# A change to a kernel

A Trainium2 kernel in raw Bass. Each change is traced through the code before it is run; then its result is given, and at the end why.

## The inputs

From the reference program:

~~~python
D_MODEL = 1024
BATCH = 1
SEQ = 256
DEPTH = 2
DEC_BATCH = 8
DEC_SEQ = 4
PAST_LEN = 1024
PAGE_SIZE = 128
N_HEADS_A = 8
HEAD_DIM_A = 64
MOBA_BLOCK = 256
MOBA_TOPK = 3
Q_CHUNK = 16
N_HEADS_R = 4
KEY_DIM_R = 128
VAL_DIM_R = 128
RET_CHUNK = 128
D_FF = 2816
EPS = 1e-6
NEG_INF = -1e30
W_A = N_HEADS_A * HEAD_DIM_A
W_RK = N_HEADS_R * KEY_DIM_R
W_RV = N_HEADS_R * VAL_DIM_R
SPLITS = (W_A, W_A, W_A, W_RK, W_RK, W_RV, W_RV, D_MODEL, D_MODEL)
D_IN = W_A * 3 + W_RK * 2 + W_RV * 2 + D_MODEL * 2
kernel_name = 'moba_retention_macaron_decode_step'
_drawn_inputs = setup_inputs
def setup_inputs(seed: int = 0) -> dict:
    key = jax.random.key(seed)
    ks = jax.random.split(key, 32)
    f32 = jnp.float32
    n_pages = PAST_LEN // PAGE_SIZE
    n_used = DEC_BATCH * n_pages
    n_pool = n_used + max(1, n_used // 4)
    def nrm(k, shape, scale):
        return jax.random.normal(k, shape, f32) * scale
    def gain(k, shape):
        return 1.0 + 0.05 * jax.random.normal(k, shape, f32)
    perm = jax.random.permutation(ks[5], n_pool).astype(jnp.int32)
    return {
        'x_prompt': nrm(ks[0], (BATCH, SEQ, D_MODEL), 1.0),
        'x_sample': nrm(ks[1], (DEC_BATCH, DEC_SEQ, D_MODEL), 1.0),
        'cache_k': nrm(ks[2], (DEPTH, n_pool, PAGE_SIZE, N_HEADS_A, HEAD_DIM_A), 1.0),
        'cache_v': nrm(ks[3], (DEPTH, n_pool, PAGE_SIZE, N_HEADS_A, HEAD_DIM_A), 1.0),
        'state_ret': nrm(ks[4], (DEPTH, DEC_BATCH, N_HEADS_R, KEY_DIM_R, VAL_DIM_R), 1.0),
        'page_table': perm[:n_used].reshape(DEC_BATCH, n_pages),
        'g_ffn1': gain(ks[6], (DEPTH, D_MODEL)),
        'w1_ffn1': nrm(ks[7], (DEPTH, D_MODEL, D_FF), D_MODEL ** -0.5),
        'w3_ffn1': nrm(ks[8], (DEPTH, D_MODEL, D_FF), D_MODEL ** -0.5),
        'w2_ffn1': nrm(ks[9], (DEPTH, D_FF, D_MODEL), D_FF ** -0.5),
        'g_mix': gain(ks[10], (DEPTH, D_MODEL)),
        'w_in': nrm(ks[11], (DEPTH, D_MODEL, D_IN), D_MODEL ** -0.5),
        'g_q': gain(ks[12], (DEPTH, HEAD_DIM_A)),
        'g_k': gain(ks[13], (DEPTH, HEAD_DIM_A)),
        'gn_gain': gain(ks[14], (DEPTH, W_RV)),
        'gn_bias': nrm(ks[15], (DEPTH, W_RV), 0.02),
        'w_pa': nrm(ks[16], (DEPTH, W_A, D_MODEL), W_A ** -0.5),
        'w_pr': nrm(ks[17], (DEPTH, W_RV, D_MODEL), W_RV ** -0.5),
        'w_o': nrm(ks[18], (DEPTH, D_MODEL, D_MODEL), D_MODEL ** -0.5),
        'g_ffn2': gain(ks[19], (DEPTH, D_MODEL)),
        'w1_ffn2': nrm(ks[20], (DEPTH, D_MODEL, D_FF), D_MODEL ** -0.5),
        'w3_ffn2': nrm(ks[21], (DEPTH, D_MODEL, D_FF), D_MODEL ** -0.5),
        'w2_ffn2': nrm(ks[22], (DEPTH, D_FF, D_MODEL), D_FF ** -0.5),
    }
def setup_inputs(seed=0):
    import zlib
    import numpy as np
    out = dict(_drawn_inputs(seed))
    spreads = {}
    factors = {'gn_bias': 6.427, 'g_q': 2.889}
    for name, (base, spread) in spreads.items():
        noise = np.random.default_rng([zlib.crc32(name.encode()), seed]).standard_normal(out[name].shape)
        drawn = base * np.exp(spread * noise) if base else spread * noise
        out[name] = __import__('jax').numpy.asarray(drawn.astype(out[name].dtype))
    for name, factor in factors.items():
        out[name] = (out[name] * factor).astype(out[name].dtype)
    return out
~~~

## The kernel

This version passes the check below. Parts that the changes do not touch are left out, as marked.

~~~python
from contextlib import ExitStack
import math
import numpy as np
import concourse.bass as bass
from concourse import mybir
F32 = mybir.dt.float32
F32R = mybir.dt.float32r
I32 = mybir.dt.int32
ALU = mybir.AluOpType
ACT = mybir.ActivationFunctionType
AX = mybir.AxisListType.X
ds = bass.ds
P = 128
# ... lines 14 to 16 left out
T = SEQ + TS
PAST, PAGE, N_POOL = 1024, 128, 80
N_PAGES = PAST // PAGE
H_A, D_A = 8, 64
# ... lines 21 to 26 left out
CW = 2 * P
# ... lines 28 to 45 left out
ZQ, ZK, ZV, ZQR, ZKR, ZVR, TOK, ZGR, ZGA, ZN = 0, 4, 8, 12, 16, 20, 24, 40, 44, 52
def z_place(m):
    return 2 * m if m < 12 else 2 * m + (ZGR - 24) if m < 18 else ZV + 2 * (m - 18) if m < 20 else ZVR + 2 * (m - 20)
C_SHAPES = (("ident", 128), ("ones", 128), ("heads", 128), ("causal", 384), ("pastb", P), ("pageb", N_PAGES), ("newb", 2 * TS),
# ... lines 50 to 63 left out
def constants():
    c = {n: np.zeros((P, w), np.float64) for n, w in C_SHAPES}
    r = np.arange(P)
    c["ident"][:] = np.eye(P)
    c["ones"][:] = 1.0
    c["heads"][:] = (r[:, None] // D_A) == (r[None, :] // D_A)
# ... lines 70 to 103 left out
    def __init__(self, sem, per_layer, credit=0, step=1):
        self.sem, self.per_layer, self.credit, self.step = sem, per_layer, credit, step
    def after(self, layer, n):
        return (layer * self.per_layer + (n + self.credit)) * self.step
def trunk(nc, x_prompt, x_sample, cache_k, cache_v, state_ret, page_table, g_ffn1, w1_ffn1, w3_ffn1, w2_ffn1,
# ... lines 109 to 111 left out
    with ctx:
        def sb(name, shape, dt=F32):
            return ctx.enter_context(nc.sbuf_tensor(name, shape, dt))
        def signal(name, per_layer=1, credit=0, step=1):
            return Signal(ctx.enter_context(nc.semaphore(name)), per_layer, credit, step)
# ... lines 117 to 119 left out
        h_lo = sb("h_lo", [P, KC, T], F32R)
        w_at = nc.sbuf_base
        w_lo = sb("w_lo", [P, 4, SLAB], F32R)
        raw = nc.alloc_sbuf_tensor_at("raw", [P, 4, SLAB], F32, offset=w_at)
        w_hi = sb("w_hi", [P, 2, SLAB], F32R)
        const = sb("const", [P, C_N])
        gains = sb("gains", [P, DEPTH * GL])
        gain_rows = sb("gain_rows", [DEPTH * GL, P])
        pages = sb("pages", [1, DEC_BATCH * N_PAGES], I32)
        pair_buf = sb("pair_buf", [P, 2, 2, 2, T])
        silu, hid_f = pair_buf[:, 0], pair_buf[:, 1]
        rstd = sb("rstd", [P, T])
        kv = sb("kv", [P, 2, 4, H_A * D_A])
        q_blocks = sb("q_blocks", [P, 4, DEC_BATCH, 32])
        mx = sb("mx", [P, 16])
        small = sb("small", [P, 2, 64])
        attn_s = sb("attn_s", [P, 2 * (PAST + TS)])
        work = sb("work", [P, 2, 2048])
        o_all = sb("o_all", [P, 2, 4, T])
        arena = sb("arena", [P, ZN, T], F32R)
        hid_hi, hid_lo = arena[:, 0:FC], arena[:, FC:2 * FC]
        spare = arena[:, 44:47, :].rearrange("p c t -> p (c t)")[:, 0:5 * P]
# ... lines 142 to 147 stand in the diff
            return nc.alloc_sbuf_tensor_at(name, shape, dt, offset=base + at)
        z = over("z", [P, ZN, T], F32, 0)
# ... lines 150 to 155 stand in the diff
        or_lo = over("or_lo", [P, 4, T], F32R, ZKR * chunk)
        mg_hi = over("mg_hi", [P, KC, T], F32R, TOK * chunk)
        mg_lo = over("mg_lo", [P, KC, T], F32R, (TOK + KC) * chunk)
        stage = over("stage", [P, 3, D_MODEL], F32, 0)
        y_rows = kv[:, :, :, :].rearrange("p s j n -> p (s j n)")[:, 0:3 * D_MODEL].rearrange("p (t d) -> p t d", t=3)
        k_tok = o_all[:, :, :, :].rearrange("p a c t -> p (a c t)")[:, 0:1536].rearrange("p (t n) -> p t n", t=3)
        oT, orT = o_all[:, 0], o_all[:, 1]
        wk = work[:, :, :].rearrange("p a n -> p (a n)")
        squares = wk[:, 0:KC * T].rearrange("p (c t) -> p c t", c=KC)
        pair_flat = pair_buf[:, :, :, :, :].rearrange("p a b c t -> p (a b c t)")
        qk_squares = pair_flat.rearrange("p (c t) -> p c t", c=8)
        squares_r = pair_flat[:, 0:4 * T].rearrange("p (c t) -> p c t", c=4)
        state_p = pair_flat[:, 4 * T:4 * T + 512].rearrange("p (h e) -> p h e", h=H_R)
        o_sample = pair_flat[:, 4 * T + 512:4 * T + 1024]
        inner = [pair_flat[:, n * 448:n * 448 + 384] for n in range(2)]
        inner_s = [pair_flat[0:TS, n * 448 + 384:n * 448 + 416] for n in range(2)]
        read_s = pair_flat[:, 896:1152]
        q_dec = [pair_flat[:, n * 448 + 416:n * 448 + 448] for n in range(2)]
        S = attn_s[:, :].rearrange("p (g k) -> p g k", g=2)
        state = attn_s[:, 0:2048].rearrange("p (a b e) -> p a b e", a=2, b=8)
        kT = work[:, :, :].rearrange("p s (j n) -> p s j n", j=4)
        probT = wk[:, 0:2048].rearrange("p (g n r) -> p g n r", g=2, n=N_PAGES)
# ... lines 178 to 180 left out
        prob_p = [over(f"prob_p{n}", [P, 4, 384], F32, (ZQR * chunk, TOK * chunk + 6144)[n]) for n in range(2)]
        def gain(layer, at):
            row, n = next((row, n) for row, n in G_PARTS if row <= at < row + n)
            col = DEPTH * row + layer * n + at - row
            return gains[:, col:col + 1]
        def cst(name, lo=0, hi=None):
            at, n = C_AT[name]
            return const[:, at + lo:at + (n if hi is None else hi)]
        ident, ones, heads = cst("ident"), cst("ones"), cst("heads")
        ps = ctx.enter_context(nc.psum_tensor("ps", [P, 8, 512], F32))
# ... lines 191 to 210 left out
        qk_sq, qk_sum, qk_ln, qk_rstd, qk_done = (signal(n, 2) for n in ("qk_sq", "qk_sum", "qk_ln", "qk_rstd", "qk_done"))
        q_blocks_done = signal("q_blocks_done")
# ... lines 213 to 233 left out
            signal(n, 2) for n in ("pp_scores", "pp_max", "pp_exp", "pp_norm", "pp_tr", "pp_tr_act", "pp_tr_dve", "pp_out", "pp_read"))
        pp_even = signal("pp_even", 2)
        pp_biased = signal("pp_biased", 2)
        new_scores, new_read = signal("new_scores"), signal("new_read")
        kv_loaded = [[signal(f"kv_loaded{s}{half}", 16, 0, 32) for half in range(2)] for s in range(2)]
        kv_used = signal("kv_used", 64, 4)
        kt_act = signal("kt_act", 32, 1)
        kt_dve = signal("kt_dve", 32, 1)
        pv_evac, pv_tr, pv_out = signal("pv_evac", 2), signal("pv_tr", 2), signal("pv_out", 2)
        sc_done = signal("sc_done", 16, 2)
        sc_read = signal("sc_read", 16, 2)
        sm_bias, sm_exp, sm_norm, sm_tr, sm_tr_act, sm_tr_dve = (
            signal(n, 2) for n in ("sm_bias", "sm_exp", "sm_norm", "sm_tr", "sm_tr_act", "sm_tr_dve"))
        oa_hi_done, oa_lo_done = signal("oa_hi_done"), signal("oa_lo_done")
        gates_done = signal("gates_done", 2)
        proj_read = signal("proj_read", DP, 2)
        merged = signal("merged", DP)
        mg_hi_done = signal("mg_hi_done", DP)
        mg_done = signal("mg_done", DP)
        LINKS = 35
        dve_link = signal("dve_link", LINKS)
        pool_passed = signal("pool_passed")
# ... lines 256 to 261 stand in the diff
            return w.rearrange("l (k p) f -> l p k f", p=P)
        up = ((by_chunks(w1_ffn1), by_chunks(w3_ffn1)), (by_chunks(w1_ffn2), by_chunks(w3_ffn2)))
        down = (by_chunks(w2_ffn1), by_chunks(w2_ffn2))
        w_in_v, w_pa_v, w_pr_v, w_o_v = (by_chunks(w) for w in (w_in, w_pa, w_pr, w_o))
        k_pages = cache_k.rearrange("l n p h d -> (l n) p (h d)")
        v_pages = cache_v.rearrange("l n p h d -> (l n) p (h d)")
        block = ctx.enter_context(nc.Block())
        @block.sync
        def _(sp):
            def load(layer, q, k, src, chunks, col):
                sp.wait_ge(slab_used.sem, slab_used.after(layer, k - 3) + q * 4)
                at = slot(layer, k)[0]
                k0, k1 = chunks
                n = k1 - k0
                dst = raw[:, at, 0:n * CW].rearrange("p (k f) -> p k f", k=n)
                sp.dma_start(dst, src[ds(layer, 1), :, k0:k1, ds(col, CW)].rearrange("l p k f -> p (l k) f"))\
                    .then_inc(raw_loaded[at].sem, 16)
            sp.dma_start(stage[:, 0:2, :], x_prompt[0].rearrange("(t p) d -> p t d", p=P)).then_inc(x_loaded.sem, 16)
            for layer in range(DEPTH):
                def up_slabs(f, first):
                    for s in range(2):
                        load(layer, 0, first + s, up[f][s], (0, KC), 0)
# ... lines 284 to 341 left out
        def _(pool):
# ... lines 343 to 345 left out
            for layer in range(DEPTH):
                def load_unit(cache, unit):
# ... lines 348 to 351 left out
                    for half in range(2):
                        pool.wait_ge(kv_used.sem, kv_used.after(layer, 2 * unit - 3 + half))
                        for j in (2 * half, 2 * half + 1):
                            pool.dma_start(kv[:, slot, j:j + 1, :], of_layer[ds(page[j], 1), :, :].rearrange("a p n -> p a n"))\
                                .then_inc(kv_loaded[slot][half].sem, 16)
# ... lines 357 to 378 left out
        def _(act):
# ... lines 380 to 385 left out
            for (row, n), arr in zip(G_PARTS[5:], (g_q, g_k)):
                for half in range(2):
                    act.dma_start(gain_rows[DEPTH * row:DEPTH * (row + 1), half * D_A:(half + 1) * D_A], arr).then_inc(gains_loaded.sem, 16)
            act.dma_start(const[:, n_first:], consts[:, n_first:]).then_inc(consts_loaded.sem, 16)
            def rows_out(i):
                act.wait_ge(y_tr.sem, i + 1)
                act.activation(y_rows[:, 0:2, i * CW:(i + 1) * CW], ps[:, 2 * (i % 2), :].rearrange("p (t d) -> p t d", t=2), ACT.Copy).then_inc(y_act.sem, 1)
            for layer in range(DEPTH):
                def hi(q, k, chunks=KC):
                    at, before = slot(layer, k)
                    act.wait_ge(raw_loaded[at].sem, raw_loaded[at].after(0, q + (before + 1)))
                    act.wait_ge(slab_used.sem, slab_used.after(layer, k - 1) + q * 4)
                    act.activation(w_hi[:, k % 2, 0:chunks * CW], raw[:, at, 0:chunks * CW], ACT.Copy).then_inc(hi_done.sem, 1)
                def hi_slab(n, chunks=KC):
                    hi(0, n, chunks)
                def rms(r, i, g0):
                    act.wait_ge(x_done.sem, x_done.after(layer, DP * r - DP + i + 1))
                    for c in (2 * i, 2 * i + 1):
                        last = act.activation(h_hi[:, c, :], xT[:, c, :], ACT.Copy, scale=gain(layer, g0 + c))
# ... lines 405 to 415 left out
                def up_hi(f, i, buf):
                    act.wait_ge(up_prod.sem, up_prod.after(layer, f * UP_PAIRS + 1) + i)
                    act.activation(hid_hi[:, ds(i * 2, 2), :], hid_f[:, buf], ACT.Copy).then_inc(hid_hi_done.sem, 1)
# ... lines 419 to 437 left out
                            rms_square(r + 1, i - 1)
                        hi_slab(first_down + 3 * i + 2, 7)
                        if f == 1 and layer == DEPTH - 1:
                            rows_out(i - 1)
                    if rms_next:
                        hi_slab(first_down + 3 * DP)
                        rms_next(DP - 1)
                        hi_slab(first_down + 3 * DP + 1)
                        rms_square(r + 1, DP - 1)
                eps_col = EPS
                hi_slab(UP1)
                act.wait_ge(gains_done.sem, 1)
                for i in range(DP - 1):
                    rms(0, i, G_FFN1)
                    rms_square(0, i)
                rms(0, DP - 1, G_FFN1)
                hi_slab(UP1 + 1)
                rms_square(0, DP - 1)
                ffn(0, 0, UP1, DOWN1, lambda i: rms(1, i, G_MIX))
                hi_slab(ZIN + 2)
                rms_end(1)
                hi_slab(ZIN + 3)
# ... lines 460 to 465 stand in the diff
                    act.wait_ge(qk_ln.sem, qk_ln.after(layer, n + 1))
# ... lines 467 to 472 stand in the diff
                qk_root(1)
                def k_transposed(u, half):
# ... lines 475 to 481 stand in the diff
                    act.activation(tok[0:rows, 2, :], ps[0:rows, 7, :], ACT.Copy).then_inc(tok_act.sem, 1)
                def sample_exp(g):
                    act.wait_ge(sm_bias.sem, sm_bias.after(layer, g + 1))
                    for n in range(5):
                        cols = slice(256 * n, min(256 * n + 256, PAST + TS))
                        last = act.activation(S[:, g, cols], S[:, g, cols], ACT.Exp, bias=small[:, g, 8 + n:9 + n],
                                              scale=SCALE_A, accum_out=small[:, g, 16 + n:17 + n])
                    last.then_inc(sm_exp.sem, 1)
                def sample_transposed(g):
                    act.wait_ge(sm_tr.sem, sm_tr.after(layer, g + 1))
                    act.activation(probT[:, g].rearrange("p n r -> p (n r)").rearrange("p (a m) -> p a m", a=2),
                                   ps[:, 2:4, :], ACT.Copy).then_inc(sm_tr_act.sem, 1)
                def heads_out(g):
                    act.wait_ge(pv_tr.sem, pv_tr.after(layer, g + 1))
                    for half in range(2):
                        rows = slice(64 * half, 64 * half + 64)
                        src = ps[rows, 6, :].rearrange("p (c j h q) -> p c j h q", c=4, j=4, q=4)[:, :, :, half, :]
                        last = act.activation(oT[rows, :, SEQ + 16 * g:SEQ + 16 * g + 16].rearrange("p c (j q) -> p c j q", j=4),
                                              src, ACT.Copy)
                    last.then_inc(pv_out.sem, 1)
                def ret_state_read(h):
                    act.wait_ge(ret_read.sem, ret_read.after(layer, h + 1))
                    act.activation(read_s, ps[:, 3, 0:2 * P], ACT.Copy).then_inc(ret_read_out.sem, 1)
                def ret_output(h):
                    act.wait_ge(ret_o.sem, ret_o.after(layer, h + 1))
                    act.activation(orT[:, h, :], ps[:, 3, 0:T], ACT.Copy).then_inc(ret_o_read.sem, 1)
                def ret_state_p(h):
                    act.wait_ge(ret_out.sem, ret_out.after(layer, h + 1))
                    act.activation(state_p[:, h, :], ps[:, 6, 0:P], ACT.Copy).then_inc(ret_act.sem, 1)
# ... lines 511 to 532 left out
                def prompt_transposed(hb):
# ... lines 534 to 536 left out
                    act.activation(probT_p[:, :, :].rearrange("p h k -> p (h k)")[:, 0:512], ps[:, 4, :], ACT.Copy).then_inc(pp_tr_act.sem, 1)
                def prompt_out(hb):
                    act.wait_ge(pp_out.sem, pp_out.after(layer, hb + 1))
                    act.activation(oT[:, 2 * hb:2 * hb + 2, 0:SEQ], ps[:, 2 + hb, :].rearrange("p (c t) -> p c t", c=2), ACT.Copy)\
# ... lines 541 to 580 left out
                act.activation(or_hi[:, :, :], orT, ACT.Copy).then_inc(or_hi_done.sem, 1)
# ... lines 582 to 587 left out
                act.activation(oa_hi[:, :, :], oT, ACT.Copy).then_inc(oa_hi_done.sem, 1)
# ... lines 589 to 593 left out
                def merge_hi(i):
                    act.wait_ge(merged.sem, merged.after(layer, i + 1))
                    act.activation(mg_hi[:, 2 * i:2 * i + 2, :], hid_f[:, i % 2], ACT.Copy).then_inc(mg_hi_done.sem, 1)
# ... lines 597 to 620 left out
        def _(pe):
# ... lines 622 to 632 left out
            pe.transpose(ps[:, 7, T:T + DEPTH * GL], gain_rows[:, :], ident[0:DEPTH * GL, 0:DEPTH * GL]).then_inc(first_tr.sem, 1)
            for c in range(KC):
                if c == KC - 1:
                    pe.wait_ge(gains_done.sem, 1)
                for t in range(3):
                    rows = P if t < 2 else TS
                    last = pe.transpose(ps[:, c, t * P:t * P + rows], stage[0:rows, t, c * P:(c + 1) * P], ident[0:rows, 0:rows])
# ... lines 640 to 644 left out
            def rows_out(i):
# ... lines 646 to 649 left out
                for t in range(3):
                    rows = P if t < 2 else TS
                    for c in range(2):
                        col = (t % 2) * CW + c * P
                        last = pe.transpose(ps[0:rows, 2 * (i % 2) + t // 2, col:col + P], xT[:, 2 * i + c, t * P:t * P + rows], ident)
                last.then_inc(y_tr.sem, 1)
            for layer in range(DEPTH):
# ... lines 657 to 701 left out
                        if n % 3 == 0:
                            pe.wait_ge(x_done.sem, x_done.after(layer, (0, 2 * DP)[f] + n // 3 - 1))
                        if n == 0:
                            pe.wait_ge(up_read.sem, up_read.after(layer, f * UP_PAIRS + UP_PAIRS - 1))
                        pe.wait_ge(hid_done.sem, hid_done.after(layer, f * UP_PAIRS + (k1 + 1) // 2))
                        slab(0, first_down + n, 4 + 2 * (n // 3 % 2), hid_hi, hid_lo, k0, k1 - k0, n % 3 == 0, n % 3 == 2)
                ffn(0, 0, UP1, DOWN1)
                first_slabs(1, ZIN)
                def quarter(m, t, part):
                    if part == 0:
                        if t == 0:
                            pe.wait_ge(split_done.sem, split_done.after(layer, ZIN + m + 1))
                        pe.wait_ge(z_done.sem, z_done.after(layer, 1 if m == 2 else 2 * m - 3 + t))
                    for k in range(4 * part, 4 * part + 4):
                        cols = slice(k * CW + t * P, k * CW + t * P + P)
                        last = triple(ps[:, t, 0:T], w_hi[:, m % 2, cols], w_lo[:, slot(layer, ZIN + m)[0], cols],
                                      h_hi[:, k, :], h_lo[:, k, :], k == 0, k == KC - 1)
                    if part == 1 and t == 0:
                        last.then_inc(half_used.sem, 1)
                    if part == 1 and t == 1:
                        last.then_inc(slab_used.sem, 1)
                def z_half(m, t):
# ... lines 724 to 734 stand in the diff
                        for t in range(2):
                            pe.transpose(ps[:, 2 + t, c * P:(c + 1) * P], z[:, zc + c, t * P:(t + 1) * P], ident)
                        if copies == 1:
                            last = pe.transpose(ps[0:TS, 7, c * P:(c + 1) * P], z[:, zc + c, SEQ:T], ident)
                        else:
                            for j in range(copies):
                                last = pe.matmul(ps[j * TS:(j + 1) * TS, 7, c * P:(c + 1) * P], z[:, zc + c, SEQ:T], ident, start=True, stop=True)
                    last.then_inc(tr_done.sem, 1)
                def transposes(u, half):
# ... lines 744 to 757 stand in the diff
                                             kT[:, u % 2, j, c * P:(c + 1) * P], start=c == 0, stop=c == 3)
                    last.then_inc(sc_done.sem, 1)
                z_half(2, 0)
# ... lines 761 to 774 stand in the diff
                    quarter(m, t, 0)
                    transposes(u, 1)
                    quarter(m, t, 1)
                    scores(u)
                    if u == 2:
                        pe.wait_ge(qk_done.sem, qk_done.after(layer, 2))
                        for g in range(2):
                            for c in range(4):
                                last = pe.matmul(ps[:, 7, g * TS:(g + 1) * TS], q_blocks[:, c, 4 * g:4 * g + 4, :].rearrange("p b n -> p (b n)"),
                                                 z[:, ZK + c, SEQ:T], start=c == 0, stop=c == 3)
                        last.then_inc(new_scores.sem, 1)
                    if u == 3:
                        pe.wait_ge(new_read.sem, new_read.after(layer, 1))
                        token_major(ZK, 1)
                    if u == 5:
                        pe.wait_ge(z_done.sem, z_done.after(layer, evicted(6)))
                        pe.wait_ge(tok_act.sem, tok_act.after(layer, 1))
                        token_major(ZV, 1)
                    if u == 10:
                        pe.wait_ge(z_done.sem, z_done.after(layer, evicted(10)))
                        pe.wait_ge(tok_act.sem, tok_act.after(layer, 2))
                        token_major(ZKR, 4)
# ... lines 797 to 800 left out
                def transpose_probs(g):
# ... lines 802 to 808 left out
                    for n in range(N_PAGES):
                        pe.transpose(ps[:, 2 + n // 4, (n % 4) * P:(n % 4 + 1) * P], S[:, g, n * P:(n + 1) * P], ident)
                    pe.transpose(ps[0:TS, 6, 0:P], S[:, g, PAST:PAST + TS], ident).then_inc(sm_tr.sem, 1)
                def value_unit(v):
                    g, n = v // 8, v % 8
                    if n == 0:
                        pe.wait_ge(sm_tr_act.sem, sm_tr_act.after(layer, g + 1))
                        pe.wait_ge(sm_tr_dve.sem, sm_tr_dve.after(layer, g + 1))
                        if g:
                            pe.wait_ge(pv_evac.sem, pv_evac.after(layer, g))
                        pe.matmul(ps[:, 7, :], probT_new[:, g, :], v_tok[0:TS, 2, :], start=True, stop=False, skip_group_check=True)
                    for j in range(4):
                        if j % 2 == 0:
                            pe.wait_ge(kv_loaded[n % 2][j // 2].sem, kv_loaded[n % 2][j // 2].after(layer, 8 + v // 2 + 1))
                        rows = slice(32 * j, 32 * j + 32)
                        last = pe.matmul(ps[rows, 7, :], probT[:, g, n, rows], kv[:, n % 2, j, :],
                                         start=False, stop=n == N_PAGES - 1, skip_group_check=True)
                        if j % 2:
                            last.then_inc(kv_used.sem, 1)
                def values_transposed(g):
# ... lines 829 to 831 left out
                    for c in range(4):
                        last = pe.transpose(ps[:, 6, c * (P - 8):c * (P - 8) + P], o_sample[:, c * P:(c + 1) * P], ident)
# ... lines 834 to 852 left out
                def ret_outputs(h):
                    pe.wait_ge(ret_in.sem, ret_in.after(layer, h + 1))
                    pe.wait_ge(ret_read_out.sem, ret_read_out.after(layer, h + 1))
                    cols = slice(h * D_R, (h + 1) * D_R)
                    inn, inn_s = inner[h % 2], inner_s[h % 2]
                    pe.matmul(ps[:, 3, 0:P], vr_tok[:, 0, cols], inn[:, 0:P], start=True, stop=True)
                    pe.matmul(ps[:, 3, P:SEQ], vr_tok[:, 0, cols], inn[:, P:SEQ], start=True, stop=False)
                    pe.matmul(ps[:, 3, P:SEQ], vr_tok[:, 1, cols], inn[:, SEQ:384], start=False, stop=True)
                    pe.matmul(ps[:, 3, SEQ:T], vr_tok[0:TS, 2, cols], inn_s, start=True, stop=True, skip_group_check=True)
                    for n in range(2):
                        last = pe.matmul(ps[:, 3, SEQ:T], read_s[:, n * P:(n + 1) * P], cst("pick", n * TS, (n + 1) * TS),
                                         start=False, stop=True, skip_group_check=True)
                    last.then_inc(ret_o.sem, 1)
# ... lines 866 to 903 left out
                def prompt_probs(hb):
# ... lines 905 to 908 left out
                    for i in range(4):
                        for t in range(3):
                            n = 3 * i + t
                            last = pe.transpose(ps[:, 4 + n // 4, n % 4 * P:(n % 4 + 1) * P], prob_p[hb][:, i, t * P:(t + 1) * P], ident)
# ... lines 913 to 918 left out
                            for i in (2 * pair, 2 * pair + 1):
                                h = 4 * hb + i
                                out = ps[64 * (i % 2):64 * (i % 2) + 64, 2 + hb, (i // 2) * SEQ:(i // 2 + 1) * SEQ]
                                cols = slice(h * D_A, (h + 1) * D_A)
                                if piece == 0:
                                    pe.matmul(out[:, 0:P], v_tok[:, 0, cols], probT_p[:, i, 0:P], start=True, stop=True)
                                elif piece == 1:
                                    pe.matmul(out[:, P:SEQ], v_tok[:, 0, cols], probT_p[:, i, P:SEQ], start=True, stop=False)
                                else:
                                    last = pe.matmul(out[:, P:SEQ], v_tok[:, 1, cols], probT_p[:, i, SEQ:384], start=False, stop=True)
                    last.then_inc(pp_out.sem, 1)
                def group_mean():
                    pe.wait_ge(ret_o_read.sem, ret_o_read.after(layer, H_R))
                    pe.wait_ge(pp_biased.sem, pp_biased.after(layer, 1))
                    for h in range(H_R):
                        last = pe.matmul(ps[:, 2 + h, 0:T], ones, orT[:, h, :], start=True, stop=True)
                    last.then_inc(gn_mean.sem, 1)
                def group_var():
                    pe.wait_ge(gn_sq.sem, gn_sq.after(layer, 1))
                    for h in range(H_R):
                        last = pe.matmul(ps[:, 2 + h, 0:T], ones, squares_r[:, h, :], start=True, stop=True)
                    last.then_inc(gn_var.sem, 1)
# ... lines 941 to 1013 stand in the diff
                quarter(20, 1, 1)
                prompt_out(1)
                values_transposed(1)
                quarter(21, 0, 0)
                quarter(21, 0, 1)
                quarter(21, 1, 0)
                quarter(21, 1, 1)
                for i in range(DP):
                    bank = 4 * (1 - i % 2)
                    pe.wait_ge(proj_read.sem, proj_read.after(layer, i - 1))
                    if i == 1:
                        pe.wait_ge(z_done.sem, z_done.after(layer, evicted(Z_SLABS)))
                        pe.wait_ge(pp_read.sem, pp_read.after(layer, 2))
                    pe.wait_ge(or_lo_done.sem, or_lo_done.after(layer, 1))
                    slab(0, PROJ + 2 * i, bank, or_hi, or_lo, 0, 4)
                    pe.wait_ge(oa_lo_done.sem, oa_lo_done.after(layer, 1))
                    slab(0, PROJ + 2 * i + 1, bank + 2, oa_hi, oa_lo, 0, 4)
                for i in range(DP):
                    if i < 2:
                        pe.wait_ge(proj_read.sem, proj_read.after(layer, DP - 1))
                    else:
                        pe.wait_ge(x_done.sem, x_done.after(layer, DP + i - 1))
# ... lines 1036 to 1042 left out
        def _(dve):
# ... lines 1044 to 1046 left out
            dve.sem_inc(kt_act.sem, 1)
            dve.sem_inc(kt_dve.sem, 1)
# ... lines 1049 to 1064 left out
            for layer in range(DEPTH):
# ... lines 1066 to 1070 left out
                def lo(q, k, chunks=KC):
                    dve.wait_ge(hi_done.sem, hi_done.after(layer, k + 1) + q * 4)
                    at, n = slot(layer, k)[0], chunks * CW
                    dve.tensor_tensor(w_lo[:, at, 0:n], raw[:, at, 0:n], w_hi[:, k % 2, 0:n].bitcast(F32), ALU.subtract)\
# ... lines 1075 to 1081 left out
                def rms(r, i, g0):
                    dve.wait_ge(h_hi_done.sem, h_hi_done.after(layer, 4 * r + i + 1))
                    for c in (2 * i, 2 * i + 1):
                        last = dve.scalar_tensor_tensor(h_lo[:, c, :], xT[:, c, :], gain(layer, g0 + c),
                                                        h_hi[:, c, :].bitcast(F32), ALU.mult, ALU.subtract)
# ... lines 1087 to 1102 left out
                def up_product(f, i, buf):
# ... lines 1104 to 1107 left out
                    at = ds(i * 2, 2)
                    dve.tensor_tensor(hid_lo[:, at, :], hid_f[:, buf], hid_hi[:, at, :].bitcast(F32), ALU.subtract).then_inc(hid_done.sem, 1)
# ... lines 1110 to 1135 left out
                        lo_slab(first_down + 3 * DP)
                    if rms_next:
                        x_add(DP - 1, first_down + 3 * DP - 1, 4 + 2 * ((DP - 1) % 2), 0.5)
                        rms_next(DP - 1)
                        lo_slab(first_down + 3 * DP + 1)
                        rms_add(r + 1, DP - 1)
                lo_slab(UP1)
                for i in range(DP - 1):
                    rms(0, i, G_FFN1)
                    rms_add(0, i)
                if layer:
                    x_add(DP - 1, 0, 6, 0.5, layer)
                rms(0, DP - 1, G_FFN1)
                lo_slab(UP1 + 1)
                rms_add(0, DP - 1)
                ffn(0, 0, UP1, DOWN1, lambda i: rms(1, i, G_MIX))
                def z_copy(m):
                    dve.wait_ge(slab_used.sem, slab_used.after(layer, ZIN + m + 1))
                    dve.tensor_tensor(z[:, 2 * m:2 * m + 2, :], ps[:, 2 * m:2 * m + 2, 0:T], rstd2, ALU.mult).then_inc(z_done.sem, 1)
                def z_half(m, t):
                    if t == 0:
                        dve.wait_ge(half_used.sem, half_used.after(layer, m - 1))
# ... lines 1158 to 1163 stand in the diff
                                             ALU.mult, ALU.mult).then_inc(qk_done.sem, 1)
                dve.wait_ge(consts_loaded.sem, 16)
                lo_slab(ZIN + 2)
                dve.wait_ge(rms_rstd.sem, rms_rstd.after(layer, 2))
                z_copy(0)
# ... lines 1169 to 1177 stand in the diff
                    for half in range(2):
                        rows, col = slice(64 * half, 64 * half + 64), 8 * c + 4 * half
# ... lines 1180 to 1195 stand in the diff
                    dve.scalar_tensor_tensor(S[:, g, n * P:(n + 1) * P], ps[:, 6, 0:P], cst("pageb", n, n + 1),
                                             cst("pastb"), ALU.add, ALU.add)
                    dve.tensor_reduce(page_sum[:, g, n:n + 1], ps[:, 6, 0:P], AX, ALU.add).then_inc(sc_read.sem, 1)
                def new_scores_read():
                    dve.wait_ge(new_scores.sem, new_scores.after(layer, 1))
                    dve.tensor_tensor(S[:, :, PAST:PAST + TS], ps[:, 7, 0:2 * TS].rearrange("p (g t) -> p g t", g=2),
                                      cst("newb").rearrange("p (g t) -> p g t", g=2), ALU.add).then_inc(new_read.sem, 1)
                kdecay = cst("kdecay").rearrange("p (t h) -> p t h", t=3)
                def key_rows():
                    dve.wait_ge(tr_done.sem, tr_done.after(layer, 3))
                    for t in range(3):
                        rows = P
                        last = dve.tensor_tensor(kd_tok[0:rows, t, :].rearrange("p (h d) -> p h d", h=H_R),
                                                 ps[0:rows, (2, 3, 7)[t], :].rearrange("p (h d) -> p h d", h=H_R),
                                                 kdecay[0:rows, t, :].unsqueeze(2).to_broadcast([rows, H_R, D_R]), ALU.mult)
                    last.then_inc(tok_dve.sem, 1)
                def sample_bias(g):
                    dve.wait_ge(new_read.sem, new_read.after(layer, 1))
                    dve.wait_ge(sc_read.sem, sc_read.after(layer, 8 * (g + 1)))
                    sg = small[:, g]
                    gate4, least, score, drop, bmax = sg[:, 32:36], sg[:, 36:37], sg[:, 40:44], sg[:, 48:53], sg[:, 56:61]
                    link(dve.tensor_reduce(gate4, page_sum[:, g, :].rearrange("p (b n) -> p b n", n=2), AX, ALU.add))
# ... lines 1218 to 1236 left out
                for u in range(2 * N_PAGES):
# ... lines 1238 to 1242 left out
                    z_half(4 + (u + 1) // 2, (u + 1) % 2)
# ... lines 1244 to 1318 left out
                def ret_lo():
                    dve.wait_ge(or_hi_done.sem, or_hi_done.after(layer, 1))
                    dve.wait_ge(or_done.sem, or_done.after(layer, 1))
                    dve.tensor_tensor(or_lo[:, :, :], orT, or_hi[:, :, :].bitcast(F32), ALU.subtract).then_inc(or_lo_done.sem, 1)
                def attn_lo():
                    dve.wait_ge(oa_hi_done.sem, oa_hi_done.after(layer, 1))
                    dve.tensor_tensor(oa_lo[:, :, :], oT, oa_hi[:, :, :].bitcast(F32), ALU.subtract).then_inc(oa_lo_done.sem, 1)
                scores_read(15)
                z_half(12, 1)
                sample_bias(1)
                sample_transposed(0)
                z_half(13, 0)
                lo_slab(ZIN + 14)
                sample_norm(1)
                z_half(13, 1)
                sample_transposed(1)
                lo_slab(ZIN + 15)
                z_half(14, 0)
                ret_mask()
                ret_operands(0)
                z_half(14, 1)
# ... lines 1340 to 1342 left out
                z_half(15, 0)
                ret_operands(2)
                z_half(15, 1)
                lo_slab(ZIN + 17)
                ret_state(1)
                z_half(16, 0)
                ret_operands(3)
                values_out(0)
                z_half(16, 1)
                lo_slab(ZIN + 18)
                ret_state(2)
                z_half(17, 0)
                ret_state(3)
                z_half(17, 1)
                prompt_bias(0)
                z_half(18, 0)
# ... lines 1359 to 1361 left out
                z_half(18, 1)
                lo_slab(ZIN + 20)
                prompt_transposed(0)
                z_half(19, 0)
# ... lines 1366 to 1368 left out
                z_half(19, 1)
# ... lines 1370 to 1372 left out
                z_half(20, 0)
                lo_slab(ZIN + 21)
                ret_lo()
                z_half(20, 1)
                attn_lo()
                lo_slab(PROJ, 4)
                z_half(21, 0)
                z_half(21, 1)
# ... lines 1381 to 1396 left out
                def merge_lo(i):
                    dve.wait_ge(mg_hi_done.sem, mg_hi_done.after(layer, i + 1))
                    dve.tensor_tensor(mg_lo[:, 2 * i:2 * i + 2, :], hid_f[:, i % 2], mg_hi[:, 2 * i:2 * i + 2, :].bitcast(F32), ALU.subtract)\
# ... lines 1400 to 1450 left out
~~~

## The check

Each version is built for the chip and then run in the instruction-level simulator with its race detector on. The run must end, and the outputs must be finite and agree with the reference within bounds. A version can fail by a data race, a semaphore race, a deadlock, NaN or inf, wrong values, a read of memory that it has not written, or a refusal by the build. The simulator fills memory that was never written with NaN and refuses most reads of bytes that still belong to an earlier tile.

## Change 1, to the kernel above

~~~diff
--- before.py
+++ after.py
@@ -142,6 +142,8 @@
         def score_pieces(hb, i):
             near, far = (2 + hb, 6)[i % 2], 4 + i % 2
             return ps[:, near, i // 2 * P:(i // 2 + 1) * P], ps[:, far, i // 2 * SEQ:(i // 2 + 1) * SEQ]
+        def key_bank(u, half):
+            return 2 if u == 0 else 4
         base = nc.sbuf_base - ZN * T * 4
         chunk = 4 * T
         def over(name, shape, dt, at):
@@ -150,6 +152,9 @@
         v_tok = over("v_tok", [P, 3, 512], F32, TOK * chunk)
         kd_tok = over("kd_tok", [P, 3, 512], F32, TOK * chunk + 6144)
         vr_tok = over("vr_tok", [P, 3, 512], F32, TOK * chunk + 12288)
+        heads_r = over("heads_r", [P, P], F32R, (TOK + 16) * chunk)
+        sq_hi = over("sq_hi", [P, 8, T], F32R, TOK * chunk)
+        sq_lo = over("sq_lo", [P, 8, T], F32R, (TOK + 8) * chunk)
         oa_hi = over("oa_hi", [P, 4, T], F32R, ZQ * chunk)
         oa_lo = over("oa_lo", [P, 4, T], F32R, ZK * chunk)
         or_hi = over("or_hi", [P, 4, T], F32R, ZQR * chunk)
@@ -256,6 +261,8 @@
         x_loaded, gains_loaded, consts_loaded = (signal(n, 1, 0, 16) for n in ("x_loaded", "gains_loaded", "consts_loaded"))
         pages_loaded = signal("pages_loaded", 1, 0, 16)
         warm_set = signal("warm_set")
+        heads_set = signal("heads_set")
+        qk_hi, qk_lo = signal("qk_hi", 2), signal("qk_lo", 2)
         first_tr, gains_done, zeroed = signal("first_tr"), signal("gains_done"), signal("zeroed")
         y_tr, y_act, y_dve, y_stored = signal("y_tr"), signal("y_act"), signal("y_dve"), signal("y_stored", 1, 0, 16)
         def by_chunks(w):
@@ -460,6 +467,8 @@
                 def qk_square(n):
                     act.wait_ge(z_done.sem, z_done.after(layer, evicted(2 * n + 2)))
                     act.activation(qk_squares[:, 4 * n:4 * n + 4], z[:, 4 * n:4 * n + 4, :], ACT.Square).then_inc(qk_sq.sem, 1)
+                    act.wait_ge(qk_sq.sem, qk_sq.after(layer, n + 1))
+                    act.activation(sq_hi[:, 4 * n:4 * n + 4], qk_squares[:, 4 * n:4 * n + 4], ACT.Copy).then_inc(qk_hi.sem, 1)
                 def qk_root(n):
                     act.wait_ge(qk_sum.sem, qk_sum.after(layer, n + 1))
                     act.activation(qk_squares[:, 4 * n:4 * n + 4], ps[:, 4:8, 0:T], ACT.Ln, bias=eps_col, scale=1.0 / D_A).then_inc(qk_ln.sem, 1)
@@ -467,6 +476,7 @@
                     act.activation(qk_squares[:, 4 * n:4 * n + 4], qk_squares[:, 4 * n:4 * n + 4], ACT.Exp, scale=-0.5).then_inc(qk_rstd.sem, 1)
                 qk_square(0)
                 hi_slab(ZIN + 4)
+                act.activation(heads_r[:, :], heads, ACT.Copy).then_inc(heads_set.sem, 1)
                 qk_root(0)
                 qk_square(1)
                 hi_slab(ZIN + 5)
@@ -475,7 +485,7 @@
                     if half == 0:
                         act.wait_ge(sc_done.sem, sc_done.after(layer, u - 1))
                     act.wait_ge(kv_used.sem, kv_used.after(layer, 2 * u + half + 1))
-                    act.activation(kT[:, u % 2, 2 * half, :], ps[:, 4, :], ACT.Copy).then_inc(kt_act.sem, 1)
+                    act.activation(kT[:, u % 2, 2 * half, :], ps[:, key_bank(u, half), :], ACT.Copy).then_inc(kt_act.sem, 1)
                 def token_rows(rows, tr, tok):
                     act.wait_ge(tr_done.sem, tr_done.after(layer, tr))
                     act.activation(tok[:, 0:2, :], ps[:, 2:4, :], ACT.Copy)
@@ -724,11 +734,14 @@
                     quarter(m, t, 0)
                     quarter(m, t, 1)
                 def qk_sums(n):
-                    pe.wait_ge(qk_sq.sem, qk_sq.after(layer, n + 1))
+                    pe.wait_ge(heads_set.sem, heads_set.after(layer, 1))
+                    pe.wait_ge(qk_hi.sem, qk_hi.after(layer, n + 1))
+                    pe.wait_ge(qk_lo.sem, qk_lo.after(layer, n + 1))
                     if n:
                         pe.wait_ge(qk_ln.sem, qk_ln.after(layer, n))
                     for c in range(4):
-                        last = pe.matmul(ps[:, 4 + c, 0:T], heads, qk_squares[:, 4 * n + c, :], start=True, stop=True)
+                        pe.matmul(ps[:, 4 + c, 0:T], heads_r[:, :], sq_hi[:, 4 * n + c, :], start=True, stop=False)
+                        last = pe.matmul(ps[:, 4 + c, 0:T], heads_r[:, :], sq_lo[:, 4 * n + c, :], start=False, stop=True)
                     last.then_inc(qk_sum.sem, 1)
                 def token_major(zc, copies):
                     for c in range(4):
@@ -744,14 +757,18 @@
                     pe.wait_ge(kv_loaded[u % 2][half].sem, kv_loaded[u % 2][half].after(layer, u // 2 + 1))
                     pe.wait_ge(kt_act.sem, kt_act.after(layer, 2 * u + half))
                     pe.wait_ge(kt_dve.sem, kt_dve.after(layer, 2 * u + half))
+                    at = key_bank(u, half)
                     for j in range(2):
                         for c in range(4):
-                            last = pe.transpose(ps[:, 4 + j, c * P:(c + 1) * P], kv[:, u % 2, 2 * half + j, c * P:(c + 1) * P], ident)
+                            last = pe.transpose(ps[:, at + j, c * P:(c + 1) * P], kv[:, u % 2, 2 * half + j, c * P:(c + 1) * P], ident)
                     last.then_inc(kv_used.sem, 1)
                 def scores(u):
                     pe.wait_ge(kt_act.sem, kt_act.after(layer, 2 * u + 2))
                     pe.wait_ge(kt_dve.sem, kt_dve.after(layer, 2 * u + 2))
                     pe.wait_ge(sc_read.sem, sc_read.after(layer, u))
+                    if u == 0:
+                        pe.wait_ge(qk_ln.sem, qk_ln.after(layer, 2))
+                        pe.wait_ge(q_blocks_done.sem, q_blocks_done.after(layer, 1))
                     for c in range(4):
                         for j in range(4):
                             last = pe.matmul(ps[32 * j:32 * j + 32, 6, 0:P], q_blocks[:, c, 4 * (u // 8) + j, :],
@@ -761,14 +778,12 @@
                 z_half(2, 1)
                 pe.wait_ge(rms_ln.sem, rms_ln.after(layer, 2))
                 pe.wait_ge(consts_loaded.sem, 16)
+                z_half(3, 0)
                 qk_sums(0)
-                z_half(3, 0)
                 z_half(3, 1)
                 z_half(4, 0)
+                z_half(4, 1)
                 qk_sums(1)
-                z_half(4, 1)
-                pe.wait_ge(qk_ln.sem, qk_ln.after(layer, 2))
-                pe.wait_ge(q_blocks_done.sem, q_blocks_done.after(layer, 1))
                 for u in range(2 * N_PAGES):
                     m, t = 5 + u // 2, u % 2
                     transposes(u, 0)
@@ -941,73 +956,73 @@
                 quarter(13, 0, 0)
                 transpose_probs(0)
                 quarter(13, 0, 1)
+                value_unit(0)
                 quarter(13, 1, 0)
                 quarter(13, 1, 1)
                 transpose_probs(1)
-                value_unit(0)
                 value_unit(1)
                 quarter(14, 0, 0)
                 quarter(14, 0, 1)
+                value_unit(2)
                 ret_inner(0)
                 quarter(14, 1, 0)
                 quarter(14, 1, 1)
-                value_unit(2)
                 value_unit(3)
                 ret_state_read(0)
                 ret_inner(1)
                 ret_outputs(0)
                 quarter(15, 0, 0)
                 ret_states(0)
+                value_unit(4)
                 quarter(15, 0, 1)
                 quarter(15, 1, 0)
                 ret_state_read(1)
                 ret_inner(2)
-                value_unit(4)
                 value_unit(5)
                 ret_outputs(1)
                 quarter(15, 1, 1)
                 ret_states(1)
                 quarter(16, 0, 0)
+                value_unit(6)
                 quarter(16, 0, 1)
                 quarter(16, 1, 0)
                 ret_state_read(2)
                 ret_inner(3)
-                value_unit(6)
                 value_unit(7)
                 ret_outputs(2)
                 quarter(16, 1, 1)
                 ret_states(2)
                 quarter(17, 0, 0)
+                value_unit(8)
+                quarter(17, 0, 1)
                 ret_state_read(3)
-                quarter(17, 0, 1)
-                ret_outputs(3)
-                value_unit(8)
                 value_unit(9)
                 quarter(17, 1, 0)
+                ret_outputs(3)
                 ret_states(3)
                 quarter(17, 1, 1)
+                value_unit(10)
                 prompt_scores(0)
                 quarter(18, 0, 0)
                 quarter(18, 0, 1)
                 group_mean()
-                value_unit(10)
                 value_unit(11)
                 quarter(18, 1, 0)
                 values_transposed(0)
                 quarter(18, 1, 1)
+                value_unit(12)
                 group_var()
                 quarter(19, 0, 0)
                 prompt_probs(0)
                 quarter(19, 0, 1)
-                value_unit(12)
                 value_unit(13)
                 prompt_out(0)
                 prompt_scores(1)
                 quarter(19, 1, 0)
                 quarter(19, 1, 1)
+                value_unit(14)
                 quarter(20, 0, 0)
                 quarter(20, 0, 1)
-                value_unit(14)
                 value_unit(15)
                 quarter(20, 1, 0)
                 prompt_probs(1)
@@ -1158,6 +1173,10 @@
                     else:
                         dve.wait_ge(slab_used.sem, slab_used.after(layer, ZIN + m + 1))
                     dve.tensor_tensor(z[:, z_place(m) + t, :], ps[:, t, 0:T], rstd[:, :], ALU.mult).then_inc(z_done.sem, 1)
+                def qk_low(n):
+                    dve.wait_ge(qk_hi.sem, qk_hi.after(layer, n + 1))
+                    dve.tensor_tensor(sq_lo[:, 4 * n:4 * n + 4], qk_squares[:, 4 * n:4 * n + 4], sq_hi[:, 4 * n:4 * n + 4].bitcast(F32), ALU.subtract)\
+                       .then_inc(qk_lo.sem, 1)
                 def qk_norm(n, g):
                     dve.wait_ge(qk_rstd.sem, qk_rstd.after(layer, n + 1))
                     dve.scalar_tensor_tensor(z[:, 4 * n:4 * n + 4, :], z[:, 4 * n:4 * n + 4, :], gain(layer, g), qk_squares[:, 4 * n:4 * n + 4, :],
@@ -1169,9 +1188,11 @@
                 z_copy(1)
                 lo_slab(ZIN + 3)
                 z_half(2, 0)
+                qk_low(0)
                 z_half(2, 1)
                 lo_slab(ZIN + 4)
                 z_half(3, 0)
+                z_half(3, 1)
                 qk_norm(0, G_Q)
                 dve.wait_ge(qk_done.sem, qk_done.after(layer, 1))
                 for c in range(4):
@@ -1180,16 +1201,16 @@
                         last = dve.tensor_copy(q_blocks[rows, c, :, col:col + 4],
                                                z[rows, ZQ + c, SEQ:T].rearrange("p (b q) -> p b q", b=8))
                 last.then_inc(q_blocks_done.sem, 1)
-                z_half(3, 1)
+                qk_low(1)
+                z_half(4, 0)
                 lo_slab(ZIN + 5)
-                z_half(4, 0)
                 qk_norm(1, G_K)
                 page_sum = small[:, :, 24:32]
                 def k_transposed(u, half):
                     if half == 0:
                         dve.wait_ge(sc_done.sem, sc_done.after(layer, u - 1))
                     dve.wait_ge(kv_used.sem, kv_used.after(layer, 2 * u + half + 1))
-                    dve.tensor_copy(kT[:, u % 2, 2 * half + 1, :], ps[:, 5, :]).then_inc(kt_dve.sem, 1)
+                    dve.tensor_copy(kT[:, u % 2, 2 * half + 1, :], ps[:, key_bank(u, half) + 1, :]).then_inc(kt_dve.sem, 1)
                 def scores_read(u):
                     g, n = u // 8, u % 8
                     dve.wait_ge(sc_done.sem, sc_done.after(layer, u + 1))
~~~

### Trace

1. Hunks in diff order.
 - `key_bank`: PSUM bank 2 for u=0, else 4.
 - `heads_r`, `sq_hi`, `sq_lo`: F32R views in the arena at chunks 40, 24–31 and 32–39.
 - Semaphores `heads_set`, `qk_hi`, `qk_lo`.
 - ACT: `qk_square` adds a rounded copy, `heads_r` is written, and `k_transposed` reads `key_bank`.
 - PE: `qk_sums` becomes two F32R matmuls per bank 4–7, and `transposes` uses `key_bank`. The waits on `qk_ln` and `q_blocks_done` move into `scores(0)`, and the prologue and `value_unit` calls are reordered.
 - DVE: `qk_low` is added, z_half/qk_norm/lo are reordered, and `k_transposed` reads `key_bank`+1.

2. Arena overlap. T=288, so a chunk is 1152 bytes. `sq_hi` and `sq_lo` fill the 16 chunks 24–39, and `heads_r` takes 512 bytes of chunk 40 (ZGR=40). Does `hid_lo` (chunks 22–43) still have a reader? ACT writes `sq_hi` after `z_done` reaches evicted(2). That needs `z_copy`, which waits `slab_used` of a z slab, later on PE than every down slab. The Trainium skill's TensorE page says matmuls complete in program order, so the FFN reads are over. `heads_r` follows on the same ACT queue.

3. Later writers there. `v_tok`, `kd_tok` and `vr_tok` cover 18432 bytes, exactly 16 chunks. Each is written after `tr_done`, incremented by PE transposes issued after `qk_sums(1)`. Chunk 40 is written by `z_half(12, 0)` (z_place 40), far behind it on PE. `spare` starts at chunk 44 and is clear of all three. Closed.

4. Who loads `heads` before ACT reads it? No `consts_loaded` wait stands at `act.activation(heads_r[:, :], heads, ACT.Copy)`. DVE, however, does `dve.wait_ge(consts_loaded.sem, 16)` before `z_copy(0)`, and ACT's preceding `qk_square(0)` waits `z_done` of both z_copies. The load is ordered through DVE.

5. Squares. ACT Square increments `qk_sq`; ACT waits it, copies to `sq_hi` and increments `qk_hi`. DVE waits `qk_hi`, writes `sq_lo` and increments `qk_lo`. PE waits `heads_set`, `qk_hi` and `qk_lo`. Could `qk_root` overwrite `qk_squares` while DVE still reads it? Ln waits `qk_sum`, which PE raises only after `qk_lo`. Counts are 2 per layer with n+1, matching `signal(n, 2)`; `heads_set` is 1 per layer.

6. Operands. Both matmul operands are F32R and written by engines as F32R; each output is 288 columns in one bank. start is True on hi and False on lo, each pair in its own bank, so accumulation is clean. `heads` is 0/1 and exact; hi plus lo keeps the square's precision. `Copy` stands in every activation table by the ScalarE page of the Trainium skill.

7. Prologue progress, PE side. `z_half(3, 0)` needs z_done 3, that is z_copy 0 and 1 plus (2,0), and split of ZIN+3; DVE issues these before any wait on `qk_sums`. `qk_sums(0)` needs `heads_set`, behind ACT's hi(ZIN+4), which needs slab ZIN+2 used: `z_half(2, 1)`, earlier on PE. (3,1) needs z_done 4, (4,0) needs 5, (4,1) needs 6.

8. DVE side. (3,1) now precedes `qk_norm(0)`. PE reaches (3,1) after `qk_sums(0)`, whose `qk_low(0)` DVE has issued. ACT `qk_square(1)` needs the z_done that (3,1) completes, then `qk_low(1)` runs. `z_half(4, 0)` waits half_used 3, raised before `qk_sums(1)`. `lo(ZIN+5)` needs hi(ZIN+5), which needs slab ZIN+3 used: (3,1). `qk_norm(1)` needs `qk_sum` 2, and everything for that precedes it. `quarter(5, 0, 0)` then needs z_done 7 (DVE's (4,0)); `quarter(5, 1, 0)` needs 8, the loop's u=0 `z_half(4, 1)`. No cycle.

9. Banks at u=0. `transposes(0, 0)` writes banks 2 and 3 while ACT may still read 4–7 for Ln. Prior readers of 2 and 3 are `z_copy(1)`: PE has waited z_done 3 or more. Half 1 waits kt counts 1 before reusing 2 and 3. `transposes(1, 0)` writes 4 and 5; does Ln still read them? `scores(0)` precedes it on PE and waits `qk_ln` 2, also covering bank 6. `transposes(1, 0)` waits both kt counts at 2, so reads of 2 and 3 are over before `token_major(ZK, 1)` at u=3.

10. `kT` slot 0 aliases `squares` in `work`. Its writers sit after `qk_root(1)` and `qk_norm(1)` in their queues, and PE has passed `rms_ln` 2. `q_blocks` is first read in `scores(0)`, after its moved wait. The keys in z are read at u=2 behind `qk_done` 2.

11. Value units. Does bank 7 get another write between units? Printed users beside it include `quarter` 0 and 1; `transpose_probs` 2, 3 and 6; `ret_outputs` 3; `group_mean` and `group_var` 2–5; `prompt_probs` 4–6; `prompt_out(0)` 2; `values_transposed` 6. None is 7. The unit order stays 0 to 15, so kv slots and `kv_used` counts hold.

12. `value_unit(0)` now precedes `quarter(13, 1, 0)` and waits both copies of group 0. DVE's `sample_transposed(0)` stands before `z_half(13, 0)` and needs only `transpose_probs(0)`. ACT's order is left out. hi(ZIN+15) ahead of its `sample_transposed(0)` would block; nothing printed shows that.

13. `value_unit(8)` waits `pv_evac` 1 from DVE `values_out(0)`, placed before `z_half(16, 1)`; unit 7 is already issued. `quarter(17, 1, 0)` before `ret_outputs(3)` needs z_done 32, (16,1), ahead of lo(ZIN+18). `z_half(17, 0)` needs only `quarter(17, 0, 1)`, now earlier. `ret_state(3)` needs `ret_states(3)`, still before `quarter(17, 1, 1)`. Pool's order around its loads is left out.

14. Forecast: no fault follows from the printed lines. The riskiest access is the transposes into banks 2 and 3 and the later reuse of 4 to 6, closed by z_done 3 and by `qk_ln` 2 in `scores(0)`. Residual doubt lies in ACT's and Pool's unprinted order around the moved value units. The version should pass.

Verdict before the run: it passes the check (chance of passing: 82 in 100).

### Result

The version passed the check.

## Why change 1 passed

A near version deadlocked:

~~~text
DeadlockException: Deadlock detected!
simulate(): machine quiescent with 23 timeline(s) still parked — deadlock:
  core 0 I-14898: parked on SemWait { wait: SyncWait { sync_type: semaphore, id: 205, ant_name: Some("qk_hi"), wait_mode: sem_ge_imm, wait_value: Some(2), wait_reg: None }, receive_overhead_ns: 7 }
  core 0 I-151: parked on SemWait { wait: SyncWait { sync_type: semaphore, id: 106, ant_name: Some("slab_used"), wait_mode: sem_ge_imm, wait_value: Some(43), wait_reg: None }, receive_overhead_ns: 0 }
[cut]
~~~

From that version to this one:

~~~diff
--- before.py
+++ after.py
@@ -144,5 +144,5 @@
             return ps[:, near, i // 2 * P:(i // 2 + 1) * P], ps[:, far, i // 2 * SEQ:(i // 2 + 1) * SEQ]
         def key_bank(u, half):
-            return 2 if u == 0 and half == 0 else 4
+            return 2 if u == 0 else 4
         base = nc.sbuf_base - ZN * T * 4
         chunk = 4 * T
@@ -478,6 +478,6 @@
                 hi_slab(ZIN + 4)
                 act.activation(heads_r[:, :], heads, ACT.Copy).then_inc(heads_set.sem, 1)
+                qk_root(0)
                 qk_square(1)
-                qk_root(0)
                 hi_slab(ZIN + 5)
                 qk_root(1)
@@ -759,6 +759,4 @@
                     pe.wait_ge(kt_dve.sem, kt_dve.after(layer, 2 * u + half))
                     at = key_bank(u, half)
-                    if u == 0 and half == 1:
-                        pe.wait_ge(qk_ln.sem, qk_ln.after(layer, 2))
                     for j in range(2):
                         for c in range(4):
@@ -770,4 +768,5 @@
                     pe.wait_ge(sc_read.sem, sc_read.after(layer, u))
                     if u == 0:
+                        pe.wait_ge(qk_ln.sem, qk_ln.after(layer, 2))
                         pe.wait_ge(q_blocks_done.sem, q_blocks_done.after(layer, 1))
                     for c in range(4):
@@ -784,6 +783,6 @@
                 z_half(3, 1)
                 z_half(4, 0)
+                z_half(4, 1)
                 qk_sums(1)
-                z_half(4, 1)
                 for u in range(2 * N_PAGES):
                     m, t = 5 + u // 2, u % 2
@@ -1194,5 +1193,4 @@
                 lo_slab(ZIN + 4)
                 z_half(3, 0)
-                qk_low(1)
                 z_half(3, 1)
                 qk_norm(0, G_Q)
@@ -1204,6 +1202,7 @@
                                                z[rows, ZQ + c, SEQ:T].rearrange("p (b q) -> p b q", b=8))
                 last.then_inc(q_blocks_done.sem, 1)
+                qk_low(1)
+                z_half(4, 0)
                 lo_slab(ZIN + 5)
-                z_half(4, 0)
                 qk_norm(1, G_K)
                 page_sum = small[:, :, 24:32]
~~~

The easiest place to break was DVE's new `qk_low(1)`. It waits for `qk_hi` 2, which ACT raises in `qk_square(1)` after `act.wait_ge(z_done.sem, z_done.after(layer, evicted(2 * n + 2)))`. For n=1 that square reads z chunks 4 to 7. `z_half(3, 1)` writes chunk 7 and is the sixth `z_done` increment of the layer (two `z_copy`, then (2,0), (2,1), (3,0), (3,1)). The body of `evicted` is left out; 6 follows from the data read and agrees with the 2 * m - 3 + t pattern.

In the near version `qk_low(1)` stood between `z_half(3, 0)` and `z_half(3, 1)`. DVE waited for ACT, and ACT waited for an increment queued behind DVE's own wait. The message agrees: a wait for `qk_hi` at 2 stays parked. It does not name the engine. DVE's `qk_low(1)` and PE's `qk_sums(1)` both wait for that value, so either may be the printed one. The `slab_used` wait at 43 is likely downstream.

This version issues `qk_low(1)` after `z_half(3, 1)` and the `q_blocks` copies. The deciding rule comes from the code: an engine's queue stalls at a wait, so the increment needed must not stand behind it. Moving those lines alone was not run.

On a chip. No chip run of this version is shown, and a pass in the simulator leaves that open.

The trace in hindsight. Step 8 decided it: "ACT `qk_square(1)` needs the z_done that (3,1) completes, then `qk_low(1)` runs", which is exactly the cycle the near version closed. Recounts hold: z_done 3, 4, 5, 6, 7 and 8, 18432 bytes, `half_used` 3. Step 14 names the bank 2 and 3 transposes as riskiest and does not single out the `qk_low(1)` order. Step 12's "needs only `transpose_probs(0)`" and step 13's "`ret_state(3)` needs `ret_states(3)`" rest on left-out functions, as do ACT's and Pool's orders. The pass settles those progress doubts for the simulated run.

To carry over. When a new wait is added to an engine's in-order queue, follow the awaited increment back through the other engine's waits and check that none needs an instruction queued behind the new wait.
